# A change to a kernel

A Trainium2 kernel in Tile. Each change is traced through the code before it is run; then its result is given, and at the end why.

## The inputs

From the reference program:

~~~python
D_MODEL = 1024
BATCH = 1
SEQ = 256
DEPTH = 2
GRID_W = 64
CTX_LEN = 256
EPS = 1e-6
DIFF_HEADS = 6
DIFF_DH = 64
DIFF_QK = DIFF_HEADS * 2 * DIFF_DH
DIFF_V = DIFF_HEADS * 2 * DIFF_DH
FOURIER_GROUPS = 4
FOURIER_GC = 64
FOURIER_W = FOURIER_GROUPS * FOURIER_GC
EVEN_IN = 2 * DIFF_QK + DIFF_V + FOURIER_W
EVEN_MIX = DIFF_V + FOURIER_W
Q_BLOCK = 128
ROPE_BASE = 10000.0
ROPE_PAIRS = DIFF_DH // 4
CHUNK = 128
SGU_GROUPS = 8
SGU_GC = 128
SGU_W = SGU_GROUPS * SGU_GC
ODD_IN = 2 * SGU_W
PEER_HEADS = 8
N_KEYS = 128
N_EXPERTS = N_KEYS * N_KEYS
PEER_TOPK = 16
PEER_DQ = 256
PEER_HALF = PEER_DQ // 2
PEER_BLOCK = 128
N_EVEN = (DEPTH + 1) // 2
N_ODD = DEPTH // 2
kernel_name = 'hybrid_diffattn_fourier_sgu_peer_dit'
_drawn_inputs = setup_inputs
def setup_inputs(seed: int = 0) -> dict:
    key = jax.random.key(seed)
    ks = jax.random.split(key, 24)
    D = D_MODEL
    def nrm(k, shape, s):
        return jax.random.normal(k, shape, jnp.float32) * s
    return {
        'x': nrm(ks[0], (BATCH, SEQ, D), 1.0),
        'c': nrm(ks[1], (BATCH, D), 1.0),
        'ctx': nrm(ks[2], (BATCH, CTX_LEN, D), 1.0),
        'c_ctx': nrm(ks[3], (D,), 1.0),
        'ada_w': nrm(ks[4], (DEPTH, D, 6 * D), 0.5 * D ** -0.5),
        'ada_b': nrm(ks[5], (DEPTH, 6 * D), 0.02),
        'norm1_g': 1.0 + nrm(ks[6], (DEPTH, D), 0.02),
        'norm2_g': 1.0 + nrm(ks[7], (DEPTH, D), 0.02),
        'final_g': 1.0 + nrm(ks[8], (D,), 0.02),
        'even_w_in': nrm(ks[9], (N_EVEN, D, EVEN_IN), D ** -0.5),
        'even_w_out': nrm(ks[10], (N_EVEN, EVEN_MIX, D), EVEN_MIX ** -0.5),
        'diff_lambda': nrm(ks[11], (N_EVEN, 4, DIFF_DH), 0.1),
        'diff_norm_g': 1.0 + nrm(ks[12], (N_EVEN, 2 * DIFF_DH), 0.02),
        'odd_w_in': nrm(ks[13], (N_ODD, D, ODD_IN), D ** -0.5),
        'odd_b_in': nrm(ks[14], (N_ODD, ODD_IN), 0.02),
        'sgu_norm_g': 1.0 + nrm(ks[15], (N_ODD, SGU_W), 0.02),
        'sgu_w': nrm(ks[16], (N_ODD, SGU_GROUPS, CHUNK, CHUNK), 0.5 * CHUNK ** -0.5),
        'sgu_b': 1.0 + nrm(ks[17], (N_ODD, SGU_GROUPS, CHUNK), 0.02),
        'odd_w_out': nrm(ks[18], (N_ODD, SGU_W, D), SGU_W ** -0.5),
        'peer_wq': nrm(ks[19], (DEPTH, D, PEER_HEADS * PEER_DQ), D ** -0.5),
        'peer_keys': nrm(ks[20], (DEPTH, PEER_HEADS, 2, N_KEYS, PEER_HALF), PEER_HALF ** -0.5),
        'peer_u': nrm(ks[21], (DEPTH, N_EXPERTS, D), D ** -0.5),
        'peer_v': nrm(ks[22], (DEPTH, N_EXPERTS, D), 0.5),
    }
def setup_inputs(seed=0):
    import zlib
    import numpy as np
    out = dict(_drawn_inputs(seed))
    spreads = {}
    factors = {'norm1_g': 4.394,
     'norm2_g': 9.095,
     'final_g': 9.051,
     'diff_norm_g': 6.034,
     'odd_b_in': 7.672,
     'sgu_norm_g': 50.073,
     'sgu_b': 26.782}
    for name, (base, spread) in spreads.items():
        noise = np.random.default_rng([zlib.crc32(name.encode()), seed]).standard_normal(out[name].shape)
        drawn = base * np.exp(spread * noise) if base else spread * noise
        out[name] = jnp.asarray(drawn.astype(out[name].dtype))
    for name, factor in factors.items():
        out[name] = (out[name] * factor).astype(out[name].dtype)
    return out
~~~

## The kernel

This version passes the check below. Parts that the changes do not touch are left out, as marked.

~~~python
import math
from contextlib import ExitStack
import numpy as np
import concourse.bass as bass
import concourse.tile as tile
from concourse import mybir
from concourse._compat import with_exitstack
F32 = mybir.dt.float32
F32R = mybir.dt.float32r
F16 = mybir.dt.float16
I32 = mybir.dt.int32
U32 = mybir.dt.uint32
AF = mybir.ActivationFunctionType
OP = mybir.AluOpType
AX = mybir.AxisListType
PSUM = bass.MemoryType.PSUM
P = 128
D = 1024
KT = 8
T = 256
EPS = 1e-6
NEG = -3.0e38
LAM_INIT = 0.8 - 0.6 * math.exp(0.0)
C_NORM = 0
C_ADAB = C_NORM + 5 * 8
C_HEADG = C_ADAB + 2 * 48
C_BU = C_HEADG + 1
C_SGUG = C_BU + 8
C_END = C_SGUG + 8
K_ID = 0
K_ONES = K_ID + 128
K_PERM = K_ONES + 128
K_COS = K_PERM + 128
K_SIN = K_COS + 256
K_DFT = K_SIN + 256
K_CH = K_DFT + 1024
K_IOTA = K_CH + 256
K_END = K_IOTA + 128
RAW_BUFS = 4
HL_BUFS = 3
AHEAD = 2
POOL_KT = 5
TB = 4
GSCALE = 16384.0
class Stream:
    def __init__(self, nc, raw_pool, hl_pool):
        self.nc = nc
        self.raw_pool, self.hl_pool = raw_pool, hl_pool
        self.specs = []
        self.raw = {}
        self.hl = {}
        self.loaded = 0
        self.freed = 0
        self.gone = set()
        self.next_split = 0
        self.pos = 0
        self.pool_kt = POOL_KT
    def add(self, src, n, kind):
        for i in range(n):
            self.specs.append((src[i], kind))
    def load(self):
        while self.loaded < len(self.specs) and self.loaded < self.freed + RAW_BUFS:
            t = self.raw_pool.tile([P, 1024], F32, name="raw")
            self.nc.sync.dma_start(t, self.specs[self.loaded][0])
            self.raw[self.loaded] = t
            self.loaded += 1
    def _free(self, n):
        self.gone.add(n)
        while self.freed in self.gone:
            self.gone.remove(self.freed)
            self.freed += 1
        self.load()
    def _split(self, n):
        nc = self.nc
        raw = self.raw.pop(n)
        hi = self.hl_pool.tile([P, KT, P], F32R, name="whi")
        lo = self.hl_pool.tile([P, KT, P], F32R, name="wlo")
# ... lines 78 to 86 left out
    def ahead(self):
        self.load()
        while self.next_split < len(self.specs) and len(self.hl) < AHEAD:
            n = self.next_split
            if n >= self.loaded:
                return
            self.next_split += 1
            if self.specs[n][1] == "split":
                self._split(n)
    def next(self):
        n = self.pos
        assert self.specs[n][1] == "split"
        if n not in self.hl:
            self.ahead()
        self.pos += 1
        return self.hl.pop(n)
    def next_raw(self):
        n = self.pos
        assert self.specs[n][1] == "raw"
        self.load()
        self.pos += 1
        return n, self.raw.pop(n)
@with_exitstack
def trunk(ctx, tc, a, out):
    nc = tc.nc
    ctx.enter_context(tc.manual_schedule())
    stat = ctx.enter_context(tc.tile_pool(name="stat", bufs=1))
    raws = ctx.enter_context(tc.tile_pool(name="raws", bufs=RAW_BUFS))
    hls = ctx.enter_context(tc.tile_pool(name="hls", bufs=HL_BUFS))
    ps = ctx.enter_context(tc.tile_pool(name="ps", bufs=2, space=PSUM))
    V, A_, G = nc.vector, nc.scalar, nc.gpsimd
    def mmb():
        return ps.tile([P, 512], F32, name="mm", bufs=2)
    def gb():
        return ps.tile([P, 512], F32, name="gg", bufs=2)
    def accb():
        return ps.tile([P, 512], F32, name="acc", bufs=4)
    S = Stream(nc, raws, hls)
    S.add(a["ada0h"], 16, "split")
    S.add(a["w_in_v"], 6, "split")
    for h in range(6):
        S.add(a["w_in_k"][h:h + 1], 1, "split")
        S.add(a["ada0t"][5 * h:5 * h + 3], 3, "raw")
        S.add(a["w_in_q"][h:h + 1], 1, "split")
        S.add(a["ada0t"][5 * h + 3:5 * h + 5], 2, "raw")
    S.add(a["w_in_f"], 2, "split")
    S.add(a["ada0t"][30:32], 2, "raw")
    S.add(a["w_out0"], 8, "split")
    def peer_specs(l):
        for i in range(2):
            S.add(a[f"wq{l}"][8 * i:8 * i + 8], 8, "split")
            S.add(a[f"keys{l}"][i:i + 1], 1, "raw")
        S.add(a[f"eu{l}"], 128, "split")
        for i in range(128):
            S.add(a[f"ev{l}"][i:i + 1], 1, "split")
            if l == 0 and i % 2 == 1 and i // 2 < 48:
                S.add(a["ada1t"][i // 2:i // 2 + 1], 1, "raw")
# ... lines 144 to 149 left out
    cT = stat.tile([P, KT, 2], F32, name="cT")
    A_.dma_start(cT, a["cT"])
    cols = stat.tile([P, C_END], F32, name="cols")
    x = stat.tile([P, KT, T], F32, name="x")
    ident = stat.tile([P, P], F32, name="ident")
    ones = stat.tile([P, P], F32, name="ones")
    rep = stat.tile([P, P, TB], F16, name="rep")
    eps = stat.tile([P, 1], F32, name="eps")
# ... lines 158 to 160 left out
    mod = stat.tile([P, 2, 48], F32, name="mod")
    sc1 = stat.tile([P, 8], F32, name="sc1")
    thi = stat.tile([P, KT, T], F32R, name="thi")
    tlo = stat.tile([P, KT, T], F32R, name="tlo")
    def ncol(i, n=1):
        return cols[:, i:i + n]
    cs = stat.tile([P, KT, 2], F32, name="cs")
    A_.activation(cs, cT, AF.Silu)
    def mm3(o, whi, wlo, xhi, xlo, start, stop):
        nc.tensor.matmul(o, lhsT=whi, rhs=xhi, start=start, stop=False)
        nc.tensor.matmul(o, lhsT=whi, rhs=xlo, start=False, stop=False)
        nc.tensor.matmul(o, lhsT=wlo, rhs=xhi, start=False, stop=stop)
    def lin(o, unit, xhi, xlo, order=range(KT)):
        whi, wlo = unit
        for j, k in enumerate(order):
            mm3(o, whi[:, k, :], wlo[:, k, :], xhi[:, k, :], xlo[:, k, :], j == 0, j == KT - 1)
    def wide(outs, units, acts):
        for half, get in enumerate(units):
            whi, wlo = get()
            for i, (o, (th, tl)) in enumerate(zip(outs, acts)):
                for k in range(4):
                    kk = half * 4 + k
                    wh = whi[:, 2 * k:2 * k + 2, :].rearrange("p a c -> p (a c)")
                    wl = wlo[:, 2 * k:2 * k + 2, :].rearrange("p a c -> p (a c)")
                    nc.tensor.matmul(o, lhsT=th[:, kk, :], rhs=wh, start=kk == 0 and i % 2 == 0, stop=False,
                                     skip_group_check=True)
                    nc.tensor.matmul(o, lhsT=th[:, kk, :], rhs=wl, start=False, stop=False,
                                     skip_group_check=True)
                    nc.tensor.matmul(o, lhsT=tl[:, kk, :], rhs=wh, start=False, stop=kk == 7 and i % 2 == 1,
                                     skip_group_check=True)
    class Norm:
        def __init__(self, pool, src):
            self.pool, self.src, self.late, self.n = pool, src, [], 0
            self.p = gb()
        def feed(self, k, lag=0):
            sq = self.pool.tile([P, T], F32, name="sq", bufs=3)
            A_.activation(sq, self.src[:, k, :], AF.Square)
            self.late.append(sq)
            self.drain(lag)
        def drain(self, lag=0):
            while len(self.late) > lag:
                nc.tensor.matmul(self.p[:, :T], lhsT=ones, rhs=self.late.pop(0), start=self.n == 0,
                                 stop=self.n == KT - 1)
                self.n += 1
        def rstd(self):
            self.drain()
            r = self.pool.tile([P, T], F32, name="rr", bufs=1)
            A_.activation(r, self.p[:, :T], AF.Sqrt, bias=eps, scale=1.0 / D)
            q = self.pool.tile([P, T], F32, name="rq", bufs=1)
            V.reciprocal(q, r)
            return q
        def apply(self, scale, shift, hi, lo):
            r = self.rstd()
            for k in range(KT):
                t = self.pool.tile([P, T], F32, name="nt", bufs=3)
                e = G if k % 3 == 2 else V
                e.tensor_tensor(t, self.src[:, k, :], r, op=OP.mult)
                h = self.pool.tile([P, T], F32, name="nh", bufs=2)
                V.tensor_scalar(h, t, scale[:, k:k + 1], shift[:, k:k + 1], op0=OP.mult, op1=OP.add)
                A_.activation(hi[:, k, :], h, AF.Copy)
                V.tensor_tensor(lo[:, k, :], h, hi[:, k, :].bitcast(F32), op=OP.subtract)
    def mod_scale(o, sc, g):
        V.scalar_tensor_tensor(o, sc, 1.0, g, op0=OP.add, op1=OP.mult)
    def split_to(hi, lo, src):
        A_.activation(hi, src, AF.Copy)
        V.tensor_tensor(lo, src, hi.bitcast(F32), op=OP.subtract)
    def residual(nrm, d, p, gate):
        V.scalar_tensor_tensor(x[:, d, :], p, gate, x[:, d, :], op0=OP.mult, op1=OP.add)
        nrm.feed(d, lag=2)
    with ExitStack() as mx:
        hst = ExitStack()
        hp = hst.enter_context(tc.tile_pool(name="m0h", bufs=1, side="right"))
        chi = hp.tile([P, KT, T], F32R, name="chi")
        clo = hp.tile([P, KT, T], F32R, name="clo")
        big = mx.enter_context(tc.tile_pool(name="m0", bufs=1))
        cst = big.tile([P, K_END], F32, name="cst")
        vt = big.tile([P, 4, 768], F32, name="vt")
        ft = big.tile([P, 2, 256], F32, name="ft")
        acc = [big.tile([P, 1024], F32, name=f"acca{i}") for i in range(2)]
        mhi = big.tile([P, KT, T], F32R, name="mhi")
        mlo = big.tile([P, KT, T], F32R, name="mlo")
        lamb = big.tile([P, 256], F32, name="lamb")
        with tc.tile_pool(name="m0n", bufs=2) as npl:
            xc = npl.tile([P, KT, T], F32, name="xc", bufs=1)
# ... lines 245 to 248 left out
            csr = npl.tile([P, KT, 4], F32R, name="csr", bufs=1)
            A_.activation(csr[:, :, 0:2], cs, AF.Copy)
            V.tensor_tensor(csr[:, :, 2:4], cs, csr[:, :, 0:2].bitcast(F32), op=OP.subtract)
            nc0, nx0 = Norm(npl, xc), Norm(npl, x)
            pa = [accb() for _ in range(4)]
            for i in range(16):
# ... lines 255 to 262 left out
                (nc0 if i < 8 else nx0).feed(k)
            ar = npl.tile([4, 2048], F32, name="ar", bufs=1)
# ... lines 265 to 273 left out
            modc = npl.tile([P, 2, 16], F32, name="modc", bufs=1)
            sc1c = npl.tile([P, 8], F32, name="sc1c", bufs=1)
# ... lines 276 to 280 left out
            nc0.apply(sc1c, modc[:, 0, 0:8], chi, clo)
            nx0.apply(sc1, mod[:, 0, 0:8], thi, tlo)
        tmp = mx.enter_context(tc.tile_pool(name="m0t", bufs=2))
        A_.dma_start(cst, a["consts"])
        A_.dma_start(lamb, a["lam"].to_broadcast([P, 256]))
        na = [0]
        def ada0(n):
            for _ in range(n):
                i = na[0]
                v, k = divmod(i, KT)
                ac = acc[v % 2]
                m, u = S.next_raw()
                if k == 0:
                    V.tensor_scalar(ac, u, cs[:, k, 0:1], None, op0=OP.mult)
                else:
                    V.scalar_tensor_tensor(ac, u, cs[:, k, 0:1], ac, op0=OP.mult, op1=OP.add)
                S._free(m)
                na[0] += 1
        def ada_cols(ac, layer, vec, c0, n):
            p = gb()
            for c in range(n):
                nc.tensor.matmul(p[:, c:c + 1], lhsT=ac[:, c * P:(c + 1) * P], rhs=ones[:, 0:1],
                                 start=True, stop=True)
            o = vec * 8 + c0
            V.tensor_tensor(mod[:, layer, o:o + n], p[:, :n], ncol(C_ADAB + layer * 48 + o, n), op=OP.add)
        acts = ([(chi[:, :, i * P:(i + 1) * P], clo[:, :, i * P:(i + 1) * P]) for i in range(2)]
                + [(thi[:, :, i * P:(i + 1) * P], tlo[:, :, i * P:(i + 1) * P]) for i in range(2)])
        def unit():
            u = S.next()
            S.ahead()
            return u
        for c in range(3):
            banks = [accb() for _ in range(2)]
            wide([banks[i // 2][:, (i % 2) * 256:(i % 2) * 256 + 256] for i in range(4)], [unit, unit], acts)
            for i in range(4):
# ... lines 316 to 318 left out
        lw = big.tile([P, 4], F32, name="lw")
        lt = big.tile([P, 64], F32, name="lt")
# ... lines 321 to 328 left out
        def rope_a(src_ps):
            s = tmp.tile([P, T], F32, name="rs")
            A_.activation(s, src_ps, AF.Copy)
            return s
        def rope_b(s, dst):
            p = gb()
            nc.tensor.matmul(p[:, :T], lhsT=cst[:, K_PERM:K_PERM + P], rhs=s, start=True, stop=True)
            m = tmp.tile([P, T], F32, name="rm")
            V.tensor_tensor(m, p[:, :T], cst[:, K_SIN:K_SIN + T], op=OP.mult)
            c = tmp.tile([P, T], F32, name="rc")
            G.tensor_tensor(c, s, cst[:, K_COS:K_COS + T], op=OP.mult)
            V.tensor_tensor(dst, m, c, op=OP.add)
        def scores(qh, kh, qt):
            E, z = [], []
            for m in range(2):
# ... lines 344 to 346 left out
                mx8 = tmp.tile([P, 8], F32, name="mx8", bufs=4)
                V.tensor_reduce(mx8[:, 0:1], p, axis=AX.X, op=OP.max)
                V.tensor_scalar(mx8[:, 1:2], mx8[:, 0:1], -0.125, None, op0=OP.mult)
                e = tmp.tile([P, 512], F32, name="e", bufs=4)
# ... lines 351 to 355 left out
            e2 = tmp.tile([P, 512], F32, name="e2", bufs=1)
            V.tensor_scalar(e2, E[1], z[1][:, 4:5], None, op0=OP.mult)
            aa = tmp.tile([P, 512], F32, name="aa", bufs=2)
            V.scalar_tensor_tensor(aa, E[0], z[0][:, 3:4], e2, op0=OP.mult, op1=OP.add)
            return aa
        def attend(h, aas):
            aT = tmp.tile([P, 4, T], F32, name="aT", bufs=1)
# ... lines 363 to 371 left out
            o = tmp.tile([P, T], F32, name="oo")
            A_.activation(o, p[:, :T], AF.Copy)
            sq = tmp.tile([P, T], F32, name="osq")
            A_.activation(sq, p[:, :T], AF.Square)
            return h, o, sq
        def head_norm(h, o, sq):
            pn = gb()
            nc.tensor.matmul(pn[:, :T], lhsT=ones, rhs=sq, start=True, stop=True)
            r = tmp.tile([P, T], F32, name="orr", bufs=1)
            A_.activation(r, pn[:, :T], AF.Sqrt, bias=eps, scale=1.0 / 128)
            q = tmp.tile([P, T], F32, name="orq", bufs=1)
            V.reciprocal(q, r)
            o2 = tmp.tile([P, T], F32, name="oo2", bufs=1)
            V.tensor_tensor(o2, o, q, op=OP.mult)
            o3 = tmp.tile([P, T], F32, name="oo3", bufs=1)
            V.tensor_scalar(o3, o2, ncol(C_HEADG), 1.0 - LAM_INIT, op0=OP.mult, op1=OP.mult)
            split_to(mhi[:, h, :], mlo[:, h, :], o3)
        st = {}
        def heads(h):
            if 0 <= h - 1 < 6:
                qh, kh = st.pop(("qk", h - 1))
                st["a", h - 1] = [scores(qh, kh, qt) for qt in range(2)]
            if ("o", h - 3) in st:
                head_norm(*st.pop(("o", h - 3)))
            if 0 <= h - 2 < 6:
                st["o", h - 2] = attend(h - 2, st.pop(("a", h - 2)))
        for h in range(6):
            kh = tmp.tile([P, 2 * T], F32, name="kh")
            qh = tmp.tile([P, T], F32, name="qh")
            p = mmb()
            u = S.next()
            ada0(3)
            S.ahead()
# ... lines 405 to 409 left out
            u = S.next()
            ada0(2)
            S.ahead()
# ... lines 413 to 417 left out
            if h in (1, 3, 5):
                v = h // 2
                ada_cols(acc[v % 2], 0, 2 + v, 0, 8)
# ... lines 421 to 426 left out
        ada0(2)
        heads(7)
        ada_cols(acc[1], 0, 5, 0, 8)
        fx = []
        for ct in range(2):
# ... lines 432 to 436 left out
            f = tmp.tile([P, 512], F32, name="fx")
# ... lines 438 to 440 left out
        for ct in range(2):
# ... lines 442 to 445 left out
            y = tmp.tile([P, T], F32, name="oo3", bufs=1)
            A_.activation(y, p2[:, :T], AF.Copy)
            split_to(mhi[:, 6 + ct, :], mlo[:, 6 + ct, :], y)
        nrm = Norm(tmp, x)
# ... lines 450 to 455 left out
        mod_scale(sc1, mod[:, 0, 32:40], ncol(C_NORM + 16, 8))
        nrm.apply(sc1, mod[:, 0, 24:32], thi, tlo)
    def peer(layer):
        with ExitStack() as px:
            sm = px.enter_context(tc.tile_pool(name="sm", bufs=1))
            wsp = px.enter_context(tc.tile_pool(name="wsp", bufs=2))
            i1T = sm.tile([P, T], F16, name="i1T")
            i2T = sm.tile([P, T], F16, name="i2T")
            gT = [sm.tile([P, T], F16, name=f"gT{i}") for i in range(2)]
            A = [px.enter_context(tc.tile_pool(name="A0", bufs=1)).tile([P, 64, T], F32, name="A0"), None]
            rt = ExitStack()
            rp = rt.enter_context(tc.tile_pool(name="rp", bufs=1))
            sc = rp.tile([P, 2, 16, P], F32, name="sc")
            with tc.tile_pool(name="rq", bufs=2) as rq:
                for half in range(2):
                    qp = rq.tile([P, 8, T], F32, name="qp", bufs=1)
# ... lines 472 to 491 left out
            def routing():
                Vv_ = rp.tile([P, 2, 16, 16], F32, name="V")
                I = rp.tile([P, 2, 16, 16], U32, name="I")
                If = rp.tile([P, 2, 16, 16], F32, name="If")
                cand = rp.tile([P, 8, 112], F32, name="cand")
                CV = rp.tile([P, 2, 8, 16], F32, name="CV")
                CI = rp.tile([P, 8, 16], U32, name="CI")
                ab = [rp.tile([P, 8, 16], I32, name=f"ab{i}") for i in range(4)]
                af = [rp.tile([P, 8, 16], F32, name=f"af{i}") for i in range(4)]
                sel = rp.tile([P, 8, 16], F32, name="sel")
                i16 = rp.tile([P, 16], F32, name="i16")
                V.tensor_copy(i16, rep[:, :16, 0])
                oh = rp.tile([P, 4, 16, 16], F32, name="oh")
                pick = [rp.tile([P, 2, 8, 16], F32, name=f"pick{i}") for i in range(2)]
                gt = rp.tile([P, 2, 8, 16], F32, name="gt")
                gs = rp.tile([P, 2, 8], F32, name="gs")
                gi = rp.tile([P, 2, 8], F32, name="gi")
                yield
                for tt in range(2):
                    for l in range(16):
                        s = sc[:, tt, l, :]
                        v, i = Vv_[:, tt, l], I[:, tt, l]
                        s2 = rp.tile([P, P], F32, name="s2", bufs=2)
# ... lines 515 to 530 left out
                    for h in range(8):
                        s = cand[:, h, :]
                        s2 = rp.tile([P, P], F32, name="s2", bufs=2)
# ... lines 534 to 584 left out
            def gphase(hf):
                late = None
                for b in range(T // 8):
                    pg = gb()
                    for q in range(8 // TB):
                        t0 = b * 8 + q * TB
                        o2 = wsp.tile([P, P, TB], F16, name="o2")
                        o1 = wsp.tile([P, 64, TB], F16, name="o1", bufs=1)
                        og = [wsp.tile([P, 64, TB], F16, name=f"og{j}") for j in range(2)]
                        V.tensor_tensor(o2, rep, i2T[:, None, t0:t0 + TB].to_broadcast([P, P, TB]),
                                        op=OP.is_equal)
                        V.tensor_tensor(o1, rep[:, hf * 64:hf * 64 + 64],
                                        i1T[:, None, t0:t0 + TB].to_broadcast([P, 64, TB]), op=OP.is_equal)
                        for j in range(2):
                            V.tensor_tensor(og[j], o1, gT[j][:, None, t0:t0 + TB].to_broadcast([P, 64, TB]),
                                            op=OP.mult)
                        if late:
                            late()
                        late = mult_in(hf, pg, o2, og, b, q)
                        yield
                late()
                yield
            def mult_in(hf, pg, o2, og, b, q):
                def f():
                    for t in range(TB):
                        for j in range(2):
                            nc.tensor.matmul(pg[:, (q * TB + t) * 64:(q * TB + t + 1) * 64],
                                             lhsT=o2[:, :, t], rhs=og[j][:, :, t], start=j == 0, stop=j == 1)
                    if q == 8 // TB - 1:
                        av = A[hf][:, :, b * 8:b * 8 + 8].rearrange("p i t -> p t i")
                        V.scalar_tensor_tensor(av, pg.rearrange("p (t i) -> p t i", i=64), 1.0 / GSCALE, av,
                                               op0=OP.mult, op1=OP.mult)
                return f
            def run(gen, n):
                for _ in range(n):
                    if next(gen, "end") == "end":
                        return True
                return False
# ... lines 623 to 625 left out
            for i in range(128):
                if i == 64:
# ... lines 628 to 631 left out
                    A[1] = px.enter_context(tc.tile_pool(name="A1", bufs=1)).tile([P, 64, T], F32, name="A1")
# ... lines 633 to 637 left out
                run(r, 2) if i < 64 else run(g0, 1)
# ... lines 639 to 642 left out
            na = 0
            pacc = None
            due = []
            def wsplit(i):
                split_to(thi[:, i % 4, :], tlo[:, i % 4, :], A[i // 64][:, i % 64, :])
            wsplit(0)
            for i in range(128):
# ... lines 650 to 665 left out
                if layer == 0 and i % 2 == 1 and i // 2 < 48:
                    if na % 8 == 0:
                        pacc = [mmb(), mmb()]
                    m, u = S.next_raw()
                    kt = na % 8
                    for hh in range(2):
                        uu = u[:, hh * 512:(hh + 1) * 512]
                        if kt == 0:
                            V.tensor_scalar(pacc[hh], uu, cs[:, kt, 0:1], None, op0=OP.mult)
                        else:
                            V.scalar_tensor_tensor(pacc[hh], uu, cs[:, kt, 0:1], pacc[hh],
                                                   op0=OP.mult, op1=OP.add)
                    S._free(m)
                    S.ahead()
                    if kt == 7:
                        am = wsp.tile([P, 1024], F32, name="am", bufs=1)
                        for hh in range(2):
                            A_.activation(am[:, hh * 512:(hh + 1) * 512], pacc[hh], AF.Copy)
                        due = [(am, na // 8, hh) for hh in range(4)]
                    na += 1
                elif due:
                    am, vec, hh = due.pop(0)
                    ada_cols(am[:, hh * 256:], 1, vec, 2 * hh, 2)
                if i < 62:
                    run(g1, 1 if i % 32 else 2)
            return [(y[d // 2][:, (d % 2) * T:(d % 2) * T + T], mod[:, layer, 40 + d:41 + d]) for d in range(8)]
    yg = peer(0)
    with ExitStack() as mx:
        big = mx.enter_context(tc.tile_pool(name="m1", bufs=1))
        tmp = mx.enter_context(tc.tile_pool(name="m1t", bufs=2))
        nrm = Norm(tmp, x)
        mod_scale(sc1, mod[:, 1, 8:16], ncol(C_NORM + 8, 8))
        for d, (p, g) in enumerate(yg):
            residual(nrm, d, p, g)
        nrm.apply(sc1, mod[:, 1, 0:8], thi, tlo)
        bvb = big.tile([P, 1024], F32, name="bvb")
        A_.dma_start(bvb, a["bv"].to_broadcast([P, 1024]))
        bsb = big.tile([P, 8, P], F32, name="bsb")
        A_.dma_start(bsb.rearrange("p g c -> p (g c)"), a["bs"].to_broadcast([P, 1024]))
        ut = big.tile([P, 8, T], F32, name="ut")
        vv = big.tile([P, 2, 1024], F32, name="vv")
        vn = big.tile([P, 2, 1024], F32, name="vn")
        st1 = big.tile([P, 16], F32, name="st1")
        for c in range(4):
            bank = accb()
            wide([bank[:, i * 256:i * 256 + 256] for i in range(2)], [unit, unit], acts[2:])
            for tt in range(2):
                z = tmp.tile([P, 256], F32, name="z")
# ... lines 714 to 726 left out
        mhi = big.tile([P, KT, T], F32R, name="m1hi")
        mlo = big.tile([P, KT, T], F32R, name="m1lo")
        for g in range(8):
# ... lines 730 to 733 left out
            s = tmp.tile([P, 2, P], F32, name="s")
# ... lines 735 to 737 left out
            mm = tmp.tile([P, T], F32, name="m")
# ... lines 739 to 742 left out
        nrm = Norm(tmp, x)
# ... lines 744 to 747 left out
        mod_scale(sc1, mod[:, 1, 32:40], ncol(C_NORM + 24, 8))
        nrm.apply(sc1, mod[:, 1, 24:32], thi, tlo)
    yg = peer(1)
    with tc.tile_pool(name="fin", bufs=2) as fin:
        nrm = Norm(fin, x)
# ... lines 753 to 755 left out
        o = fin.tile([P, KT, T], F32, name="fo", bufs=1)
# ... lines 757 to 761 left out
def _shape_constants():
    c = np.zeros((P, K_END), np.float32)
    c[:, K_ID:K_ID + P] = np.eye(P)
    c[:, K_ONES:K_ONES + P] = 1.0
    perm = np.zeros((P, P))
    for m in range(2):
        for i in range(64):
            q, r = divmod(i, 16)
            s = m * 64 + (q ^ 1) * 16 + r
            perm[s, m * 64 + i] = -1.0 if q % 2 == 0 else 1.0
    c[:, K_PERM:K_PERM + P] = perm
    rows = T // 64
    rr = np.repeat(np.arange(rows, dtype=np.float32), 64)
    cc = np.tile(np.arange(64, dtype=np.float32), rows)
    inv = (np.float32(10000.0) ** (-np.arange(16, dtype=np.float32) / np.float32(16))).astype(np.float32)
    ar = (rr[:, None] * inv).astype(np.float32)
    ac = (cc[:, None] * inv).astype(np.float32)
    ang = np.concatenate([ar, ar, ac, ac], axis=-1).astype(np.float64)
    c[:, K_COS:K_COS + T] = np.tile(np.cos(ang).T, (2, 1))
    c[:, K_SIN:K_SIN + T] = np.tile(np.sin(ang).T, (2, 1))
    j = np.arange(T)
    th = 2 * np.pi * ((j[:, None] * j[None, :]) % T) / T
    cs = np.concatenate([np.cos(th), np.sin(th)], axis=1) / 128.0
    c[:, K_DFT:K_DFT + 512] = cs[:P]
    c[:, K_DFT + 512:K_DFT + 1024] = cs[P:]
    j = np.arange(64)
    th = 2 * np.pi * ((j[:, None] * j[None, :]) % 64) / 64
    for g in range(2):
        c[g * 64:(g + 1) * 64, K_CH + g * 64:K_CH + (g + 1) * 64] = np.cos(th)
        c[g * 64:(g + 1) * 64, K_CH + P + g * 64:K_CH + P + (g + 1) * 64] = -np.sin(th)
    c[:, K_IOTA:K_IOTA + P] = np.arange(P)
    return c
def _units(w):
    n = w.shape[1] // P
    return np.ascontiguousarray(w.reshape(KT, P, n, P).transpose(2, 1, 0, 3)).reshape(n, P, 1024)
def _wide(w):
    n = w.shape[1] // 256
    return np.ascontiguousarray(w.reshape(2, 4, P, n, 256).transpose(3, 0, 2, 1, 4)).reshape(2 * n, P, 1024)
def _long(w):
    n = w.shape[1] // 1024
    return np.ascontiguousarray(w.reshape(KT, P, n, 1024).transpose(2, 0, 1, 3)).reshape(KT * n, P, 1024)
def _cols(v):
    return np.asarray(v).reshape(-1, P).T
def _layout(i):
    f = {k: np.asarray(v) for k, v in i.items()}
    a = {}
    a["xT"] = _cols_tokens(f["x"][0])
    a["ctxT"] = _cols_tokens(f["ctx"][0])
    a["cT"] = np.ascontiguousarray(np.stack([_cols(f["c"][0]), _cols(f["c_ctx"])], axis=-1))
    a["cols"] = np.ascontiguousarray(np.concatenate(
        [_cols(f["norm1_g"][0]), _cols(f["norm1_g"][1]), _cols(f["norm2_g"][0]), _cols(f["norm2_g"][1]),
         _cols(f["final_g"]), _cols(f["ada_b"][0]), _cols(f["ada_b"][1]), _cols(f["diff_norm_g"][0]),
         _cols(f["odd_b_in"][0, :1024]), _cols(f["sgu_norm_g"][0])], axis=1))
    a["consts"] = _shape_constants()
    a["lam"] = np.ascontiguousarray(f["diff_lambda"].reshape(1, 256))
    a["ada0h"] = _long(f["ada_w"][0][:, :2048])
    a["ada0t"] = _long(f["ada_w"][0][:, 2048:])
    a["ada1t"] = _long(f["ada_w"][1])
    w = f["even_w_in"][0]
    a["w_in_q"] = _units(w[:, :768])
    a["w_in_k"] = _units(w[:, 768:1536])
    a["w_in_v"] = _wide(w[:, 1536:2304])
    a["w_in_f"] = _wide(w[:, 2304:])
    a["w_out0"] = _units(f["even_w_out"][0])
    a["o_in_u"] = _units(f["odd_w_in"][0][:, :1024])
    a["o_in_v"] = _wide(f["odd_w_in"][0][:, 1024:])
    a["bv"] = np.ascontiguousarray(f["odd_b_in"][:, 1024:])
    a["bs"] = np.ascontiguousarray(f["sgu_b"].reshape(1, 1024))
    a["sgu_wT"] = np.ascontiguousarray(f["sgu_w"][0].transpose(2, 0, 1)).reshape(1, P, 1024)
    a["w_out1"] = _units(f["odd_w_out"][0])
    for l in range(2):
        a[f"wq{l}"] = _units(f["peer_wq"][l])
        k = f["peer_keys"][l].reshape(2, 8, P, P)
        a[f"keys{l}"] = np.ascontiguousarray(k.transpose(0, 3, 1, 2)).reshape(2, P, 1024)
        e = f["peer_u"][l].reshape(P, P, KT, P)
        a[f"eu{l}"] = np.ascontiguousarray(e.transpose(0, 3, 2, 1)).reshape(P, P, 1024)
        a[f"ev{l}"] = np.ascontiguousarray(f["peer_v"][l]).reshape(P, P, 1024)
    return a
def _cols_tokens(t):
    return np.ascontiguousarray(t.reshape(T, KT, P).transpose(2, 1, 0))
def kernel(**inputs):
# ... lines 843 to 847 left out
    for n, v in arrays.items():
        aps[n] = nc.dram_tensor(f"in_{n}", v.shape, mybir.dt.from_np(v.dtype), kind="ExternalInput").ap()
    out = nc.dram_tensor("out_0_dram", (P, KT, T), F32, kind="ExternalOutput").ap()
# ... lines 851 to 856 left out
~~~

## The check

Each version is built for the chip and then run in the instruction-level simulator with its race detector on. The run must end, and the outputs must be finite and agree with the reference within bounds. A version can fail by a data race, a semaphore race, a deadlock, NaN or inf, wrong values, a read of memory that it has not written, or a refusal by the build. The simulator fills memory that was never written with NaN and refuses most reads of bytes that still belong to an earlier tile. Tile gives a tile its slot at its first write; tiles of one tag take their slots in the order in which the code first writes them, while other ready work may be reordered; a deadlock over slots is found when the kernel is built.

## Change 1, to the kernel above

~~~diff
--- before.py
+++ after.py
@@ -126,11 +126,8 @@
     S.add(a["w_in_v"], 6, "split")
     for h in range(6):
         S.add(a["w_in_k"][h:h + 1], 1, "split")
-        S.add(a["ada0t"][5 * h:5 * h + 3], 3, "raw")
         S.add(a["w_in_q"][h:h + 1], 1, "split")
-        S.add(a["ada0t"][5 * h + 3:5 * h + 5], 2, "raw")
     S.add(a["w_in_f"], 2, "split")
-    S.add(a["ada0t"][30:32], 2, "raw")
     S.add(a["w_out0"], 8, "split")
     def peer_specs(l):
         for i in range(2):
@@ -139,8 +136,6 @@
         S.add(a[f"eu{l}"], 128, "split")
         for i in range(128):
             S.add(a[f"ev{l}"][i:i + 1], 1, "split")
-            if l == 0 and i % 2 == 1 and i // 2 < 48:
-                S.add(a["ada1t"][i // 2:i // 2 + 1], 1, "raw")
     peer_specs(0)
     S.add(a["o_in_v"], 8, "split")
     S.add(a["o_in_u"], 8, "split")
@@ -175,26 +170,31 @@
         for j, k in enumerate(order):
             mm3(o, whi[:, k, :], wlo[:, k, :], xhi[:, k, :], xlo[:, k, :], j == 0, j == KT - 1)
     def wide(outs, units, acts):
-        for half, get in enumerate(units):
-            whi, wlo = get()
-            for i, (o, (th, tl)) in enumerate(zip(outs, acts)):
-                for k in range(4):
-                    kk = half * 4 + k
-                    wh = whi[:, 2 * k:2 * k + 2, :].rearrange("p a c -> p (a c)")
-                    wl = wlo[:, 2 * k:2 * k + 2, :].rearrange("p a c -> p (a c)")
-                    nc.tensor.matmul(o, lhsT=th[:, kk, :], rhs=wh, start=kk == 0 and i % 2 == 0, stop=False,
-                                     skip_group_check=True)
-                    nc.tensor.matmul(o, lhsT=th[:, kk, :], rhs=wl, start=False, stop=False,
-                                     skip_group_check=True)
-                    nc.tensor.matmul(o, lhsT=tl[:, kk, :], rhs=wh, start=False, stop=kk == 7 and i % 2 == 1,
-                                     skip_group_check=True)
+        parts = [get() for get in units]
+        for i0 in range(0, len(outs), 2):
+            for half, (whi, wlo) in enumerate(parts):
+                for i in range(i0, i0 + 2):
+                    o, (th, tl) = outs[i], acts[i]
+                    for k in range(4):
+                        kk = half * 4 + k
+                        wh = whi[:, 2 * k:2 * k + 2, :].rearrange("p a c -> p (a c)")
+                        wl = wlo[:, 2 * k:2 * k + 2, :].rearrange("p a c -> p (a c)")
+                        nc.tensor.matmul(o, lhsT=th[:, kk, :], rhs=wh, start=kk == 0 and i % 2 == 0,
+                                         stop=False, skip_group_check=True)
+                        nc.tensor.matmul(o, lhsT=th[:, kk, :], rhs=wl, start=False, stop=False,
+                                         skip_group_check=True)
+                        nc.tensor.matmul(o, lhsT=tl[:, kk, :], rhs=wh, start=False,
+                                         stop=kk == 7 and i % 2 == 1, skip_group_check=True)
     class Norm:
-        def __init__(self, pool, src):
-            self.pool, self.src, self.late, self.n = pool, src, [], 0
+        def __init__(self, pool, src, scale=None):
+            self.pool, self.src, self.late, self.n, self.scale = pool, src, [], 0, scale
             self.p = gb()
+            self.xs = pool.tile([P, KT, T], F32, name="xs", bufs=1) if scale is not None else None
         def feed(self, k, lag=0):
             sq = self.pool.tile([P, T], F32, name="sq", bufs=3)
             A_.activation(sq, self.src[:, k, :], AF.Square)
+            if self.xs is not None:
+                V.tensor_scalar(self.xs[:, k, :], self.src[:, k, :], self.scale[:, k:k + 1], None, op0=OP.mult)
             self.late.append(sq)
             self.drain(lag)
         def drain(self, lag=0):
@@ -209,16 +209,62 @@
             q = self.pool.tile([P, T], F32, name="rq", bufs=1)
             V.reciprocal(q, r)
             return q
-        def apply(self, scale, shift, hi, lo):
+        def apply(self, shift, hi, lo):
             r = self.rstd()
             for k in range(KT):
-                t = self.pool.tile([P, T], F32, name="nt", bufs=3)
-                e = G if k % 3 == 2 else V
-                e.tensor_tensor(t, self.src[:, k, :], r, op=OP.mult)
-                h = self.pool.tile([P, T], F32, name="nh", bufs=2)
-                V.tensor_scalar(h, t, scale[:, k:k + 1], shift[:, k:k + 1], op0=OP.mult, op1=OP.add)
-                A_.activation(hi[:, k, :], h, AF.Copy)
-                V.tensor_tensor(lo[:, k, :], h, hi[:, k, :].bitcast(F32), op=OP.subtract)
+                t = self.pool.tile([P, T], F32, name="nt", bufs=4)
+                e = G if k in (2, 4, 6) else V
+                e.tensor_tensor(t, self.xs[:, k, :], r, op=OP.mult)
+                A_.activation(hi[:, k, :], t, AF.Identity, bias=shift[:, k:k + 1])
+                V.scalar_tensor_tensor(lo[:, k, :], t, shift[:, k:k + 1], hi[:, k, :].bitcast(F32),
+                                       op0=OP.add, op1=OP.subtract)
+        def normed(self):
+            r = self.rstd()
+            for k in range(KT):
+                (G if k % 2 else V).tensor_tensor(self.src[:, k, :], self.src[:, k, :], r, op=OP.mult)
+    adas = ctx.enter_context(tc.tile_pool(name="adas", bufs=2))
+    class Ada:
+        def __init__(self, src, layer, first, acc, copy=None):
+            self.src, self.layer, self.first, self.acc, self.copy = src, layer, first, acc, copy
+            self.tiles, self.loaded, self.n, self.due = {}, 0, 0, []
+            self.load(2)
+        def load(self, upto):
+            while self.loaded < min(upto, self.src.shape[0]):
+                t = adas.tile([P, 512], F32, name="ada")
+                nc.sync.dma_start(t, self.src[self.loaded])
+                self.tiles[self.loaded] = t
+                self.loaded += 1
+        def step(self, n=1):
+            for _ in range(n):
+                if self.n >= self.src.shape[0]:
+                    return
+                self.load(self.n + 1)
+                chunk, k = divmod(self.n, KT)
+                u = self.tiles.pop(self.n)
+                if k == 4:
+                    self.cols()
+                if k == 0:
+                    self.ac = self.acc()
+                    V.tensor_scalar(self.ac, u, cs[:, k, 0:1], None, op0=OP.mult)
+                else:
+                    V.scalar_tensor_tensor(self.ac, u, cs[:, k, 0:1], self.ac, op0=OP.mult, op1=OP.add)
+                if k == KT - 1:
+                    self.due.append((chunk, self.ac))
+                self.n += 1
+        def cols(self):
+            while self.due:
+                chunk, ac = self.due.pop(0)
+                if self.copy:
+                    am = self.copy()
+                    A_.activation(am, ac, AF.Copy)
+                    ac = am
+                p = gb()
+                for c in range(4):
+                    nc.tensor.matmul(p[:, c:c + 1], lhsT=ac[:, c * P:(c + 1) * P], rhs=ones[:, 0:1],
+                                     start=True, stop=True)
+                o = self.first + 4 * chunk
+                V.tensor_tensor(mod[:, self.layer, o:o + 4], p[:, :4],
+                                ncol(C_ADAB + self.layer * 48 + o, 4), op=OP.add)
     def mod_scale(o, sc, g):
         V.scalar_tensor_tensor(o, sc, 1.0, g, op0=OP.add, op1=OP.mult)
     def split_to(hi, lo, src):
@@ -236,7 +282,6 @@
         cst = big.tile([P, K_END], F32, name="cst")
         vt = big.tile([P, 4, 768], F32, name="vt")
         ft = big.tile([P, 2, 256], F32, name="ft")
-        acc = [big.tile([P, 1024], F32, name=f"acca{i}") for i in range(2)]
         mhi = big.tile([P, KT, T], F32R, name="mhi")
         mlo = big.tile([P, KT, T], F32R, name="mlo")
         lamb = big.tile([P, 256], F32, name="lamb")
@@ -249,7 +294,9 @@
             csr = npl.tile([P, KT, 4], F32R, name="csr", bufs=1)
             A_.activation(csr[:, :, 0:2], cs, AF.Copy)
             V.tensor_tensor(csr[:, :, 2:4], cs, csr[:, :, 0:2].bitcast(F32), op=OP.subtract)
-            nc0, nx0 = Norm(npl, xc), Norm(npl, x)
+            xn = npl.tile([P, KT, T], F32, name="xn", bufs=1)
+            A_.dma_start(xn, a["xT"])
+            nc0, nx0 = Norm(npl, xc), Norm(npl, xn)
             pa = [accb() for _ in range(4)]
             for i in range(16):
                 v, k = divmod(i, KT)
@@ -260,7 +307,15 @@
                         rhs = unit[j].rearrange("p a b -> p (a b)")[:, c * 512:c * 512 + 512]
                         nc.tensor.matmul(pa[2 * v + c][0:4, :], lhsT=csr[:, k, :], rhs=rhs,
                                          start=k == 0 and j == 0, stop=k == KT - 1 and j == 1)
-                (nc0 if i < 8 else nx0).feed(k)
+                if i == 8:
+                    nc0.normed()
+                if i < 8:
+                    nc0.feed(k)
+                elif i < 12:
+                    nx0.feed(2 * (i - 8))
+                    nx0.feed(2 * (i - 8) + 1)
+                elif i == 12:
+                    nx0.normed()
             ar = npl.tile([4, 2048], F32, name="ar", bufs=1)
             pt = mmb()
             for i in range(4):
@@ -278,31 +333,18 @@
                 V.tensor_tensor(dst, pv[:, :, 2 + j], modc[:, 1, :], op=OP.add)
             mod_scale(sc1c, modc[:, 0, 8:16], ncol(C_NORM, 8))
             mod_scale(sc1, mod[:, 0, 8:16], ncol(C_NORM, 8))
-            nc0.apply(sc1c, modc[:, 0, 0:8], chi, clo)
-            nx0.apply(sc1, mod[:, 0, 0:8], thi, tlo)
+            for src, sc, shift, hi, lo in ((xc, sc1c, modc[:, 0, 0:8], chi, clo),
+                                           (xn, sc1, mod[:, 0, 0:8], thi, tlo)):
+                for k in range(KT):
+                    h = npl.tile([P, T], F32, name="nh", bufs=3)
+                    V.tensor_scalar(h, src[:, k, :], sc[:, k:k + 1], shift[:, k:k + 1],
+                                    op0=OP.mult, op1=OP.add)
+                    A_.activation(hi[:, k, :], h, AF.Copy)
+                    (G if k % 2 else V).tensor_tensor(lo[:, k, :], h, hi[:, k, :].bitcast(F32), op=OP.subtract)
         tmp = mx.enter_context(tc.tile_pool(name="m0t", bufs=2))
         A_.dma_start(cst, a["consts"])
         A_.dma_start(lamb, a["lam"].to_broadcast([P, 256]))
-        na = [0]
-        def ada0(n):
-            for _ in range(n):
-                i = na[0]
-                v, k = divmod(i, KT)
-                ac = acc[v % 2]
-                m, u = S.next_raw()
-                if k == 0:
-                    V.tensor_scalar(ac, u, cs[:, k, 0:1], None, op0=OP.mult)
-                else:
-                    V.scalar_tensor_tensor(ac, u, cs[:, k, 0:1], ac, op0=OP.mult, op1=OP.add)
-                S._free(m)
-                na[0] += 1
-        def ada_cols(ac, layer, vec, c0, n):
-            p = gb()
-            for c in range(n):
-                nc.tensor.matmul(p[:, c:c + 1], lhsT=ac[:, c * P:(c + 1) * P], rhs=ones[:, 0:1],
-                                 start=True, stop=True)
-            o = vec * 8 + c0
-            V.tensor_tensor(mod[:, layer, o:o + n], p[:, :n], ncol(C_ADAB + layer * 48 + o, n), op=OP.add)
+        ada0 = Ada(a["ada0t"], 0, 16, lambda: tmp.tile([P, 512], F32, name="acca"))
         acts = ([(chi[:, :, i * P:(i + 1) * P], clo[:, :, i * P:(i + 1) * P]) for i in range(2)]
                 + [(thi[:, :, i * P:(i + 1) * P], tlo[:, :, i * P:(i + 1) * P]) for i in range(2)])
         def unit():
@@ -311,7 +353,9 @@
             return u
         for c in range(3):
             banks = [accb() for _ in range(2)]
+            ada0.load(ada0.n + 2)
             wide([banks[i // 2][:, (i % 2) * 256:(i % 2) * 256 + 256] for i in range(4)], [unit, unit], acts)
+            ada0.step(9)
             for i in range(4):
                 A_.activation(vt[:, i, c * 256:(c + 1) * 256],
                               banks[i // 2][:, (i % 2) * 256:(i % 2) * 256 + 256], AF.Copy)
@@ -399,34 +443,31 @@
             kh = tmp.tile([P, 2 * T], F32, name="kh")
             qh = tmp.tile([P, T], F32, name="qh")
             p = mmb()
-            u = S.next()
-            ada0(3)
-            S.ahead()
+            u = unit()
+            ada0.load(ada0.n + 2)
+            ada0.step(3)
             for (xh, xl), o in (((chi, clo), p[:, 0:T]), ((thi, tlo), p[:, T:])):
                 lin(o, u, xh, xl)
             A_.activation(kh[:, 0:T], p[:, 0:T], AF.Copy)
             ks = rope_a(p[:, T:])
             p = mmb()
-            u = S.next()
-            ada0(2)
-            S.ahead()
+            u = unit()
+            ada0.load(ada0.n + 2)
+            ada0.step(3)
             lin(p[:, :T], u, thi, tlo)
             qs = rope_a(p[:, :T])
             rope_b(ks, kh[:, T:])
             rope_b(qs, qh)
             st["qk", h] = (qh, kh)
-            if h in (1, 3, 5):
-                v = h // 2
-                ada_cols(acc[v % 2], 0, 2 + v, 0, 8)
             heads(h)
         heads(6)
         bank = mmb()
         wide([bank[:, i * 256:i * 256 + 256] for i in range(2)], [unit, unit], acts[2:])
         A_.activation(ft.rearrange("p t c -> p (t c)"), bank, AF.Copy)
         hst.close()
-        ada0(2)
         heads(7)
-        ada_cols(acc[1], 0, 5, 0, 8)
+        ada0.step(64)
+        ada0.cols()
         fx = []
         for ct in range(2):
             p = accb()
@@ -446,15 +487,15 @@
             y = tmp.tile([P, T], F32, name="oo3", bufs=1)
             A_.activation(y, p2[:, :T], AF.Copy)
             split_to(mhi[:, 6 + ct, :], mlo[:, 6 + ct, :], y)
-        nrm = Norm(tmp, x)
+        mod_scale(sc1, mod[:, 0, 32:40], ncol(C_NORM + 16, 8))
+        nrm = Norm(tmp, x, sc1)
         for d in range(8):
             p = mmb()
             u = S.next()
             S.ahead()
             lin(p[:, :T], u, mhi, mlo, (0, 1, 2, 3, 4, 6, 7, 5))
             residual(nrm, d, p[:, :T], mod[:, 0, 16 + d:17 + d])
-        mod_scale(sc1, mod[:, 0, 32:40], ncol(C_NORM + 16, 8))
-        nrm.apply(sc1, mod[:, 0, 24:32], thi, tlo)
+        nrm.apply(mod[:, 0, 24:32], thi, tlo)
     def peer(layer):
         with ExitStack() as px:
             sm = px.enter_context(tc.tile_pool(name="sm", bufs=1))
@@ -635,14 +676,13 @@
                 S.ahead()
                 lin(p[:, :T], u, thi, tlo)
                 A_.activation(A[i // 64][:, i % 64, :], p[:, :T], AF.Gelu_apprx_tanh)
-                run(r, 2) if i < 64 else run(g0, 1)
+                run(r, 1 + i % 2) if i < 64 else run(g0, 1)
             while not run(g0, 1):
                 pass
             g1 = gphase(1)
             y = [accb() for _ in range(4)]
-            na = 0
-            pacc = None
-            due = []
+            if layer == 0:
+                ada1 = Ada(a["ada1t"], 1, 0, mmb, lambda: wsp.tile([P, 512], F32, name="am", bufs=1))
             def wsplit(i):
                 split_to(thi[:, i % 4, :], tlo[:, i % 4, :], A[i // 64][:, i % 64, :])
             wsplit(0)
@@ -663,41 +703,23 @@
                                      skip_group_check=True)
                     nc.tensor.matmul(o, lhsT=elo[:, d, :], rhs=whi, start=False, stop=i == 127 and d % 2 == 1,
                                      skip_group_check=True)
-                if layer == 0 and i % 2 == 1 and i // 2 < 48:
-                    if na % 8 == 0:
-                        pacc = [mmb(), mmb()]
-                    m, u = S.next_raw()
-                    kt = na % 8
-                    for hh in range(2):
-                        uu = u[:, hh * 512:(hh + 1) * 512]
-                        if kt == 0:
-                            V.tensor_scalar(pacc[hh], uu, cs[:, kt, 0:1], None, op0=OP.mult)
-                        else:
-                            V.scalar_tensor_tensor(pacc[hh], uu, cs[:, kt, 0:1], pacc[hh],
-                                                   op0=OP.mult, op1=OP.add)
-                    S._free(m)
-                    S.ahead()
-                    if kt == 7:
-                        am = wsp.tile([P, 1024], F32, name="am", bufs=1)
-                        for hh in range(2):
-                            A_.activation(am[:, hh * 512:(hh + 1) * 512], pacc[hh], AF.Copy)
-                        due = [(am, na // 8, hh) for hh in range(4)]
-                    na += 1
-                elif due:
-                    am, vec, hh = due.pop(0)
-                    ada_cols(am[:, hh * 256:], 1, vec, 2 * hh, 2)
+                if layer == 0:
+                    ada1.load(ada1.n + 2)
+                    ada1.step(1)
                 if i < 62:
                     run(g1, 1 if i % 32 else 2)
+            if layer == 0:
+                ada1.cols()
             return [(y[d // 2][:, (d % 2) * T:(d % 2) * T + T], mod[:, layer, 40 + d:41 + d]) for d in range(8)]
     yg = peer(0)
     with ExitStack() as mx:
         big = mx.enter_context(tc.tile_pool(name="m1", bufs=1))
         tmp = mx.enter_context(tc.tile_pool(name="m1t", bufs=2))
-        nrm = Norm(tmp, x)
         mod_scale(sc1, mod[:, 1, 8:16], ncol(C_NORM + 8, 8))
+        nrm = Norm(tmp, x, sc1)
         for d, (p, g) in enumerate(yg):
             residual(nrm, d, p, g)
-        nrm.apply(sc1, mod[:, 1, 0:8], thi, tlo)
+        nrm.apply(mod[:, 1, 0:8], thi, tlo)
         bvb = big.tile([P, 1024], F32, name="bvb")
         A_.dma_start(bvb, a["bv"].to_broadcast([P, 1024]))
         bsb = big.tile([P, 8, P], F32, name="bsb")
@@ -740,13 +762,13 @@
             split_to(mhi[:, g, :], mlo[:, g, :], mm)
         S._free(m)
         S.ahead()
-        nrm = Norm(tmp, x)
+        mod_scale(sc1, mod[:, 1, 32:40], ncol(C_NORM + 24, 8))
+        nrm = Norm(tmp, x, sc1)
         for d in range(8):
             p = mmb()
             lin(p[:, :T], unit(), mhi, mlo)
             residual(nrm, d, p[:, :T], mod[:, 1, 16 + d:17 + d])
-        mod_scale(sc1, mod[:, 1, 32:40], ncol(C_NORM + 24, 8))
-        nrm.apply(sc1, mod[:, 1, 24:32], thi, tlo)
+        nrm.apply(mod[:, 1, 24:32], thi, tlo)
     yg = peer(1)
     with tc.tile_pool(name="fin", bufs=2) as fin:
         nrm = Norm(fin, x)
@@ -797,9 +819,9 @@
 def _wide(w):
     n = w.shape[1] // 256
     return np.ascontiguousarray(w.reshape(2, 4, P, n, 256).transpose(3, 0, 2, 1, 4)).reshape(2 * n, P, 1024)
-def _long(w):
-    n = w.shape[1] // 1024
-    return np.ascontiguousarray(w.reshape(KT, P, n, 1024).transpose(2, 0, 1, 3)).reshape(KT * n, P, 1024)
+def _long(w, c=1024):
+    n = w.shape[1] // c
+    return np.ascontiguousarray(w.reshape(KT, P, n, c).transpose(2, 0, 1, 3)).reshape(KT * n, P, c)
 def _cols(v):
     return np.asarray(v).reshape(-1, P).T
 def _layout(i):
@@ -815,8 +837,8 @@
     a["consts"] = _shape_constants()
     a["lam"] = np.ascontiguousarray(f["diff_lambda"].reshape(1, 256))
     a["ada0h"] = _long(f["ada_w"][0][:, :2048])
-    a["ada0t"] = _long(f["ada_w"][0][:, 2048:])
-    a["ada1t"] = _long(f["ada_w"][1])
+    a["ada0t"] = _long(f["ada_w"][0][:, 2048:], 512)
+    a["ada1t"] = _long(f["ada_w"][1], 512)
     w = f["even_w_in"][0]
     a["w_in_q"] = _units(w[:, :768])
     a["w_in_k"] = _units(w[:, 768:1536])
~~~

### Trace

1. Hunks in order.
- Specs: the raw `ada0t` and `ada1t` units leave the stream.
- `wide`: fetches both units first, then loops over output pairs (tags `whi`, `wlo`).
- `Norm`: optional `xs` (8 KiB), new `apply`, new `normed`.
- `adas` pool (2 x 2 KiB) and class `Ada`; `acca` moves to `m0t` as [P, 512].
- Prologue: `xn` in `npl`, normalised in place, with an own scale-and-split loop.
- The V loop, heads and fourier part call `ada0.step`; `mod_scale` moves ahead of its `Norm`.
- Peer: `run(r, 1 + i % 2)`; `ada1` accumulates in an `mm` bank and copies to `am` [P, 512].
- Layout: `_long(..., 512)`.

2. Stream order. Every removed `S.next_raw()` matches a removed spec: 5 per head x 6, plus 2, plus 48. The keys and `sgu_wT` stay raw. The order `w_in_k[h]`, `w_in_q[h]` matches the two `unit()` calls per head. Positions agree.

3. Does `wide` hold too many weight tiles? HL_BUFS = 3 and AHEAD = 2. Take c = 0, with 16 and 17 ready. The first `unit()` pops 16 and splits 18. The second pops 17 and splits 19, whose slot is that of 16, and no matmul reading 16 has been emitted. Thus the write of 19 must wait for later-emitted PE work, and the cycle has to be sought per queue.

4. Following it: the wide matmuls need units 16 and 17 (splits emitted earlier), `chi`/`thi` (earlier), and `accb` banks, whose previous readers are earlier on their queues. Nothing from split 19, or from what stands behind it on Vector, Scalar, Pool or sync, is needed by this `wide`. PE runs through all 4 outputs, releases 16, and split 19 goes on. The last trip, c = 2, needs copies of c = 0, emitted before this trip's splits. The fourier `wide` uses one `mm` bank with earlier readers; the four in `m1` use `acc` banks freed by the residuals or earlier copies.

5. Would the build accept a first write emitted before its predecessor's last reader? `aa` has `bufs=2`, and `heads(2)` calls `scores(1)`, writing two `aa`, before `attend(0)` is handed the older two. So that shape is already met in a version that builds, and step 4 shows the queues contain no cycle. `_split` itself is left out, but whichever engines it uses, PE does not wait on it for this call.

6. Accumulation in `wide`. Pair i0 = 0: output 0, kk = 0 has `start=True`, which clears the bank's bits; output 1's first matmul finds its columns clear and overwrites. Half 1 uses kk = 4..7 with no start. The PSUM page of the Trainium skill gives this as a working idiom for disjoint columns. Pair 2, 3 uses the other bank. Values are kept.

7. Ada loads. `ada0t` is 4096 columns: 8 chunks x 8 = 64 tiles. Steps: 3 x 9 = 27, then 6 x 6 = 36, making 63, and `step(64)` takes the last and returns. `load(n + 2)` at n writes tile n+1 into the slot of n-1, whose step is already emitted; inside `step`, `load(n + 1)` finds n-1 consumed. Sync waits always point backward. `ada1` starts with all 64 consumed. No cycle.

8. Are all mod columns written? `ada0`: first = 16, 4 per chunk, 16..47. Chunk c's `cols` falls at k = 4 of chunk c+1; chunk 7's at `ada0.cols()`, ahead of `mod_scale(sc1, mod[:, 0, 32:40], ...)` and the gates. `ada1`: 6144/512 = 12 chunks, 96 steps, complete at i = 95, with the last `cols` after the loop; columns 0..47. At most two `acca` or two `mm` tiles live at once, since c is read at k = 4, before c+2 begins.

9. Operands. Vector accumulates fp32 in PSUM with one PSUM tensor input (`self.ac`) and SBUF `u`; legal. The ones matmul takes `ac` from SBUF: `acca` directly, or `am` after the Scalar copy. In the changed lines Pool touches only `xs`, `nt`, `rq`, `xn`/`xc`, `nh` and the hi/lo tiles, all SBUF.

10. PSUM tag `gg`, 2 banks. `nc0` and `nx0` take both and finish at i = 8 and i = 12. `ada0.cols` uses a bank and drains it by the Vector add at once. In the peer loop `cols` may fall between `pg = gb()` and its first write; the slot comes at first write, so the pending `pg` takes its bank later. Later Norms hold one `gg` bank and no `cols` runs during them.

11. `normed`: all eight `nc0` feeds are done at i = 8. `nx0` feeds 0..7 over i = 8..11, then i = 12. `xn` is filled by its own DMA before the first Square, so `x` stays raw for the residuals. The result src * r * scale + shift is the old formula.

12. New `apply`: `xs` is written in `feed` after the residual on the same slice, with `sc1` set before. t = x*scale*r; Scalar writes t + shift rounded into hi; Vector forms (t + shift) - hi. Algebra is unchanged and only fp32 rounding moves. The second `m1` Norm rewrites `sc1` after the first one's feeds, which Tile orders. No printed Norm still calls the old signature.

13. Space, peer with A1. stat: 64+640+8192+512+512+1024+32+384+32+16384+64 = 27840. raws 16384, hls 24576, adas 4096, sm 2048, A0 and A1 131072. wsp: o2 2048, o1 512, og 2048, am 2048 = 6656. Total 212672 against about 212,800, so about 150 bytes remain. The old total was 210624. Lines left out (158 to 160, 650 to 665) could hold a tile; the printed ones fit.

14. Space in m0: 72896 with stat, streams and adas, `m0h` 16384, `m0` 41248, `m0t` about 64640: 195168. It fits.

15. Does routing finish? Its budget over i < 64 drops from 128 to 32 + 64 = 96 yields. Yields and the lines at `i == 64` are left out, so this cannot be settled, and no printed line makes it fail.

16. Layout: `_long(w, 512)` gives units ordered chunk-major, k-minor, matching `divmod(self.n, KT)`, and DRAM [P, 512] matches the tile.

17. Weighing: no printed line yields a fault. The riskiest new access is the split into the slot of a held unit in `wide`, closed by the PE queue needing only earlier-emitted splits and copies. The remaining doubts are the margin of about 150 bytes and the reduced routing budget. The forecast is that the version passes.

Verdict before the run: it passes the check (chance of passing: 69 in 100).

### Result

The version passed the check.

## Why change 1 passed

A near version deadlocked:

~~~text
DeadlockException: Deadlock detected!
Tile gg_1072 (needed by I-1073, InstMatmult from kernel.py::261) is waiting for a slot of tag 'gg' (without tag= or offset=, a tile's tag is its name) of pool 'ps' (bufs=2); all of that tag's slots are held by gg_1058, gg_1065.
Tile raw_1092 (needed by I-1093, InstDMACopy from kernel.py::64) is waiting for a slot of tag 'raw' (without tag= or offset=, a tile's tag is its name) of pool 'raws' (bufs=4); all of that tag's slots are held by raw_1020, raw_803, raw_810, raw_952.
[cut]
~~~

From that version to this one (the hunks that bear on the fault; 4 others are left out):

~~~diff
--- before.py
+++ after.py
@@ -242,4 +242,6 @@
                 chunk, k = divmod(self.n, KT)
                 u = self.tiles.pop(self.n)
+                if k == 4:
+                    self.cols()
                 if k == 0:
                     self.ac = self.acc()
@@ -352,5 +354,4 @@
         for c in range(3):
             banks = [accb() for _ in range(2)]
-            ada0.cols()
             ada0.load(ada0.n + 2)
             wide([banks[i // 2][:, (i % 2) * 256:(i % 2) * 256 + 256] for i in range(4)], [unit, unit], acts)
@@ -459,5 +460,4 @@
             rope_b(qs, qh)
             st["qk", h] = (qh, kh)
-            ada0.cols()
             heads(h)
         heads(6)
~~~

The place that breaks most easily is tag `acca` (`bufs=2`): chunk c+2 may be first written only when the ones matmuls reading chunk c do not depend on work behind that write.

In the near version the V loop ran `ada0.cols()` before each `ada0.step(9)`, so tiles 0 to 26 were consumed and chunk 2, complete at n = 23, was left due. Head 0 then steps n = 27 to 32. At n = 32 Vector opens chunk 4 in chunk 2's slot, but chunk 2's reader was emitted after both `rope_b` calls. Each `rope_b` holds one `gg` bank until its Vector read `V.tensor_tensor(m, p[:, :T], ...)`, and those reads stand behind the blocked Vector write. The message fits: a matmul needs `gg_1072` while `gg_1058` and `gg_1065` hold both slots. Counted from the hunk header, line 261 of the near version is the ones matmul of `cols`, so `gg_1072` is the `cols` bank, and the two held are the two `rope_b` banks written just before it. The printed part of the message does not name `acca`; that wait is read from the code. The `raw` wait likely follows from a split stuck on the same queue.

Now `if k == 4: self.cols()` reads chunk 2 at n = 28, before n = 32 and before `rope_b`, and its Vector add frees the `gg` bank at once. The deciding rule comes from the code's order, which `tc.manual_schedule()` keeps on Vector, and from the message. The near version gave no program, so nothing reached a chip.

The trace in hindsight. The forecast was right. Step 8 decided it: "c is read at k = 4, before c+2 begins" is the very line that separates this version from the deadlocked one. Step 10 added that `cols` takes a `gg` bank and drains it at once. Neither traced head 0, where n = 28 and n = 32 fall and where two `rope_b` banks could close the cycle. The counts of 63 steps, 212672 and 195168 bytes and 96 yields recompute. The pass settles the doubts of steps 13 and 15 for this check: any hidden tile fits and routing finishes. Step 5 leaned on `attend` and `_split`, whose lines are left out.

To carry over. When an accumulator in a tag of two slots is read by a deferred call, find the step that opens chunk c+2 and check that chunk c's reader is emitted before it, and that no PSUM bank the reader needs is freed only by work queued behind that write.
